# A change to a kernel

A Trainium2 kernel in raw Bass for eight cores. Each change is traced through the code before it is run; then its result is given, and at the end why.

## The inputs

From the reference program:

~~~python
D_MODEL = 1024
BATCH = 8
SEQ = 4096
DEPTH = 1
DA_HEADS = 4
DA_V_DIM = D_MODEL // (2 * DA_HEADS)
DA_HEAD_DIM = DA_V_DIM // 2
A_QK = DA_HEADS * 2 * DA_HEAD_DIM
A_V = DA_HEADS * DA_V_DIM
Q_BLOCK = 128
GLA_HEADS = 4
GLA_DV = D_MODEL // (2 * GLA_HEADS)
GLA_DK = GLA_DV // 2
B_QK = GLA_HEADS * GLA_DK
B_V = GLA_HEADS * GLA_DV
GLA_GATE_RANK = 16
GLA_TAU = 16.0
GLA_CHUNK = 64
RMS_EPS = 1e-6
SPLITS = (A_QK, A_QK, A_V, A_V,
          B_QK, B_QK, B_V, B_V, GLA_GATE_RANK,
          D_MODEL, D_MODEL)
D_IN = sum(SPLITS)
kernel_name = 'hybrid_diffattn_gla_gated_merge'
def setup_inputs(seed: int = 0) -> dict:
    key = jax.random.key(seed)
    ks = jax.random.split(key, 16)
    L = DEPTH
    nrm = jax.random.normal
    f32 = jnp.float32
    return {
        'x': nrm(ks[0], (BATCH, SEQ, D_MODEL), f32),
        'g_pre': 1.0 + 0.05 * nrm(ks[1], (L, D_MODEL), f32),
        'w_in': nrm(ks[2], (L, D_MODEL, D_IN), f32) * D_MODEL ** -0.5,
        'lam_q1': 0.1 * nrm(ks[3], (L, DA_HEAD_DIM), f32),
        'lam_k1': 0.1 * nrm(ks[4], (L, DA_HEAD_DIM), f32),
        'lam_q2': 0.1 * nrm(ks[5], (L, DA_HEAD_DIM), f32),
        'lam_k2': 0.1 * nrm(ks[6], (L, DA_HEAD_DIM), f32),
        'g_sub_a': 1.0 + 0.05 * nrm(ks[7], (L, DA_V_DIM), f32),
        'w_alpha': nrm(ks[8], (L, GLA_GATE_RANK, B_QK), f32) * GLA_GATE_RANK ** -0.5,
        'b_alpha': 0.1 * nrm(ks[9], (L, B_QK), f32),
        'g_sub_b': 1.0 + 0.05 * nrm(ks[10], (L, GLA_DV), f32),
        'w_up_a': nrm(ks[11], (L, A_V, D_MODEL), f32) * A_V ** -0.5,
        'w_up_b': nrm(ks[12], (L, B_V, D_MODEL), f32) * B_V ** -0.5,
        'w_out': nrm(ks[13], (L, D_MODEL, D_MODEL), f32) * D_MODEL ** -0.5,
        'g_post': 1.0 + 0.05 * nrm(ks[14], (L, D_MODEL), f32),
    }
~~~

## The kernel

This version passes the check below. Parts that the changes do not touch are left out, as marked.

~~~python
import math
from contextlib import ExitStack
import numpy as np
import ml_dtypes
import concourse.bass as bass
import concourse.mybir as mybir
from concourse.bass_utils import run_bass_kernel_spmd
F32 = mybir.dt.float32
BF16 = mybir.dt.bfloat16
AF = mybir.ActivationFunctionType
ALU = mybir.AluOpType
AX = mybir.AxisListType
S = 4096
D = 1024
T = 512
NT = S // T
# ... lines 17 to 19 left out
SLOPES = [2.0 ** (-8.0 * (h + 1) / 4) for h in range(4)]
C_QA, C_KA, C_VA, C_ZA, C_QB, C_VB, C_ZB, C_LR, C_GA, C_GB = 0, 512, 1024, 1536, 2048, 2560, 3072, 3584, 3600, 4624
W_QA, W_KA, W_VA, W_ZA, W_QK, W_VB, W_ZB, W_G, W_U, W_O = 0, 1, 2, 3, 4, 5, 6, 7, 11, 13
PLAIN_COL = {W_QA: C_QA, W_KA: C_KA, W_VA: C_VA, W_ZA: C_ZA, W_QK: C_QB, W_VB: C_VB, W_ZB: C_ZB}
# ... lines 24 to 29 stand in the diff
TURN_A = lambda t: 1 <= t < NT - 1
# ... lines 31 to 36 stand in the diff
        self.pool = pool
        self.seq = seq
        self.i = None
        self.users = []
        self.left = 0
# ... lines 42 to 50 stand in the diff
        self.stream = None
        self.work = {}
        self.early_key = None
        self.pools, self.fifo, self.made, self.given, self.base, self.limit = {}, {}, {}, {}, {}, {}
# ... lines 55 to 63 left out
    def at(self, *stream):
        self.stream = stream
    def buf(self, pool):
        self.made[pool] += 1
        return _Buf(pool, self.made[pool] - 1)
    def op(self, alts, fn, reads=(), writes=(), dma=None, nbytes=0, mode=None, atom=None, claim=(), after=(), table=None):
        o = _Op()
        o.alts, o.fn, o.eng = alts, fn, None
        o.is_dma, o.nbytes = dma is not None, nbytes
        o.sem, o.val, o.needs_inc = dma, 0, o.is_dma
        o.idx, o.mode, o.atom, o.table = len(self.ops), mode, atom, table
        o.stream = self.stream
# ... lines 76 to 82 stand in the diff
            if w is not None:
                deps[w.idx] = (w, 0)
        for k in writes:
            for r in self.readers.get(k, ()):
                deps.setdefault(r.idx, (r, 1))
            w = self.last_writer.get(k)
            if w is not None and deps.get(w.idx, (w, 9))[1] != 0:
                deps[w.idx] = (w, 2)
        deps.pop(o.idx, None)
        o.deps = list(deps.values())
        pre = {}
# ... lines 94 to 99 left out
        o.pre = [r for i, r in pre.items() if i not in deps]
# ... lines 101 to 119 left out
    def schedule(self):
        ops = self.ops
        free = dict.fromkeys(ENGS, 0.0)
# ... lines 123 to 144 left out
        def place(pool):
            best, bt = None, 0.0
            late = self.limit[pool] is not None and self.given[pool] >= self.limit[pool]
            for i, b in enumerate(pools[pool][:self.base[pool]] if late else pools[pool]):
                if b is None:
                    return i, 0.0
                if b.left == 0:
                    t = max(u.fin for u in b.users) + SEM_LAT
                    if best is None or t < bt:
                        best, bt = i, t
            return best, bt
        while len(order) < len(ops):
            best = None
            placed = {}
            for e in ENGS:
                ef = free[e]
                for o in avail[e]:
# ... lines 162 to 169 left out
                    for b in o.bufs:
                        if b.i is None:
# ... lines 172 to 177 left out
                            if i is None:
# ... lines 179 to 181 left out
                        else:
                            for u in b.before:
                                if u.fin + SEM_LAT > st:
# ... lines 185 to 193 stand in the diff
            for b in o.bufs:
                if b.i is None:
                    i, _t = place(b.pool)
                    old = pools[b.pool][i]
                    b.before = list(old.users) if old is not None else ()
                    b.i = i
                    pools[b.pool][i] = b
# ... lines 201 to 206 stand in the diff
            occ, tail = o.alts[e]
            if e == "pe" and o.mode != pe_mode:
                st += 0.1
                pe_mode = o.mode
            if e == "act" and o.table is not None and o.table != table:
                st += 1.29
                table = o.table
# ... lines 214 to 220 stand in the diff
            if e == "pe" and o.atom is not None:
                if lock is None:
                    lock, lock_left = o.atom, atoms[o.atom]
# ... lines 224 to 226 left out
            order.append(o)
            for s in o.succ:
                s.nleft -= 1
                if s.nleft == 0:
                    r = 0.0
                    for d, _ in s.deps:
                        if d.eng == "pe" and "pe" in s.alts:
                            t = d.start
                        elif "pe" in s.alts:
                            t = d.fin + 0.11
                        else:
                            t = d.fin + SEM_LAT
                        r = max(r, t)
                    s.ready = r
                    for a in s.alts:
# ... lines 242 to 247 stand in the diff
        for e in ENGS:
            for x in avail[e][:5]:
                print(e, x.idx, [(b.pool, b.seq, b.i) for b in x.bufs])
    def bodies(self, sem_of):
        ops = self.ops
        def waits(o, d, kind):
            if d.is_dma or d.eng != o.eng:
                return True
            return o.eng in ("act", "dve", "pool")
        for o in ops:
# ... lines 258 to 262 left out
        for o in ops:
            if o.is_dma:
                name = o.sem()
                dcnt[name] = dcnt.get(name, 0) + 16
                o.sem, o.val = sem_of(name), dcnt[name]
            elif o.needs_inc:
                cnt[o.eng] += 1
                o.sem, o.val = sem_of(o.eng), cnt[o.eng]
# ... lines 271 to 273 left out
        for n, o in enumerate(ops):
            kn = known[o.eng]
            need = []
            for d in sorted((d for d, kind in o.deps if waits(o, d, kind)), key=lambda d: -at_issue[d.idx][0]):
                if kn.get(id(d.sem), 0) >= d.val:
                    continue
                need.append((d.sem, d.val))
# ... lines 281 to 283 left out
                kn[id(d.sem)] = max(kn.get(id(d.sem), 0), d.val)
            waits_of[o.idx] = need
            at_issue[o.idx] = (n, dict(kn) if o.needs_inc else None)
        def make(eng_name):
            my_ops = [o for o in ops if o.eng == eng_name]
            def body(e):
                for o in my_ops:
                    need = {}
                    for sem, v in waits_of[o.idx]:
                        need[id(sem)] = (sem, max(v, need.get(id(sem), (None, 0))[1]))
# ... lines 294 to 302 left out
def _dve(n, rate=1.0, scalars=0):
    return (0.068 + 0.06 * scalars + n / rate / 960.0, 0.095)
# ... lines 305 to 308 left out
def _build(ntiles=NT):
    nc = bass.Bass("TRN2", target_bir_lowering=False, dynamic_dma_scratch_size=1024)
    def din(name, shape, dt=F32):
        return nc.dram_tensor(name, shape, dt, kind="ExternalInput").ap()
# ... lines 313 to 325 left out
    wsc = nc.dram_tensor("wsc", [NCHUNK, 128, 4096], BF16).ap()
    with ExitStack() as es:
# ... lines 328 to 331 left out
        KT = SB("KT", [128, 4, S], BF16)
        V = SB("V", [128, 4 * NT, 4, 130], BF16)
        NW = 3
        NWX = 2
        vx = V[:, 2 * NT:4 * NT, :, :].rearrange("p g h c -> p (g h c)")
        wbuf = [SB(f"wbuf{i}", [128, 4096], BF16) for i in range(NW)] + [vx[:, i * 4096:(i + 1) * 4096] for i in range(NWX)]
        wlr = SB("wlr", [128, 8, 32], BF16)
        walpha = SB("walpha", [128, 256], BF16)
        xr = [SB(f"xr{i}", [128, 1024], F32) for i in range(2)]
        xa = [SB(f"xa{i}", [128, 1024], F32) for i in range(2)] + xr
        hT = [SB(f"hT{i}", [128, 8, T], BF16) for i in range(2)]
        QT = [SB(f"QT{i}", [128, 4, T], BF16) for i in range(2)]
# ... lines 344 to 374 left out
        eft = SB("eft", [128, 8], F32)
# ... lines 376 to 387 left out
        wlr_st = tmp[1][:, 0:128].rearrange("p (kc c) -> p kc c", kc=8)
        walpha_st = tmp[1][:, 128:384]
        NSTG = 8
        stg = [KT[:, i // 2, 2048 + (i % 2) * 1024:2048 + (i % 2 + 1) * 1024].bitcast(F32) for i in range(NSTG)]
        sqk = SB("sqk", [128, 2, T], BF16)
        block2 = SB("block2", [128, 2, 32], BF16)
        ones = SB("ones", [128, 128], BF16)
        norm = SB("norm", [128, NT + 2], F32)
        okay = SB("okay", [128, 1], BF16)
        flag = SB("flag", [128, 1], mybir.dt.int32)
        qk = PSM("qk", [128, 4, 512], F32)
# ... lines 399 to 406 stand in the diff
            sems = {}
            def sem_of(name):
# ... lines 409 to 420 stand in the diff
                return P.op({"sp": (0.38, 0.0)}, lambda e: e.dma_start(out=fn_out(), in_=src), reads=reads, writes=writes, dma=sem,
                            nbytes=nbytes)
            def copy(out_f, in_f, reads, writes, n, psum=True, bf_in=False, engs=("dve", "act")):
                alts = {}
                if "dve" in engs:
                    alts["dve"] = _dve(n, (2.0 if bf_in else 1.0) if psum else 2.0)
                if "act" in engs:
                    alts["act"] = _act(n, psum)
                if "pool" in engs:
                    alts["pool"] = _pool(n)
                def fn(e):
                    if e is nc.scalar:
                        return e.activation(out=out_f(), in_=in_f(), func=AF.Copy)
                    return e.tensor_copy(out=out_f(), in_=in_f())
# ... lines 435 to 441 stand in the diff
                return P.op(_pe(n), lambda e: e.matmul(out=out_f(), lhsT=lf(), rhs=rf(), start=start, stop=stop, **kw),
                            reads=reads, writes=writes, mode=mode, atom=atom, claim=claim, after=after)
            def transpose(out_f, in_f, reads, writes, after=()):
                return P.op(_pe(128), lambda e: e.transpose(out=out_f(), in_=in_f(), identity=ident[:]), reads=list(reads) + ["ident"],
                            writes=writes, mode="full", after=after)
            consts = ((ident[:], ident_d, "ident", 0), (smalls[:], smalls_d, "smalls", 0),
                      (eft[:], ef_d, "eft", 1), (lamv, lamv_d, "lamv", 1), (tri4[:], tri_d, "tri4", 1),
                      (rmask[:], rmask_d, "rmask", 1), *((walpha_st[32 * j:32 * j + 16, :], w_alpha, f"wast{j}", 1) for j in range(4)),
                      (wlr_st, w_in[:, C_LR:C_LR + 16].rearrange("(kc p) c -> p kc c", p=128), "wlrst", 1), (gpost[:], gpost_d, "gpost", 2))
            for n in range(3):
                P.at((-3, -0.95, -0.3)[n], 0)
                keys = []
                for dst, src, key, m in consts:
                    if m == n:
                        load(lambda dst=dst: dst, src, lambda n=n: f"cst{n}", [key], 60000)
                        keys.append(key)
                for k in keys:
                    P.last_writer[k] = P.ops[-1]
            P.at(-0.95, 0)
            setup = {"lamv": P.buf("tmp"), "w": P.buf("tmp")}
            b_lam, b_w = setup["lamv"], setup["w"]
            b_lam.i, b_w.i = 0, 1
            P.pools["tmp"][0], P.pools["tmp"][1] = b_lam, b_w
            def small(eng, n, fn, reads, writes):
                return P.op({eng: _pool(n) if eng == "pool" else (_act(n) if eng == "act" else _dve(n))}, fn, reads=reads, writes=writes)
# ... lines 467 to 472 left out
            if near:
# ... lines 474 to 504 left out
            small("dve", 128, lambda e: e.tensor_tensor(out=wlr[:, :, 0:16], in0=wlr_st, in1=smalls[:, 0:8].unsqueeze(2).to_broadcast([128, 8, 16]),
                                                        op=ALU.mult), ["wlrst", "smalls", "wlzero", b_w], ["wlr"])
            def fill(t):
                P.at(t, t + 1, "fill")
            converted = set()
            WB = [-0.2] * 3 + [0.5] * 4 + [1.5] * 8
            def piece(w, k, c, src, rearr, scale, skey):
                b = P.buf("stg")
                P.op({"sp": (0.38, 0.0)}, lambda e: e.dma_start(out=stg[b.i] if rearr is None else stg[b.i].rearrange("p (a c) -> p a c", a=rearr), in_=src),
                     writes=[b], dma=lambda: f"stg{b.i}", nbytes=262144, claim=[w])
                def fn(e):
                    dst = wbuf[w.i][:, k * 512:(k + 1) * 512]
# ... lines 517 to 523 stand in the diff
                    P.op({"sp": (0.38, 0.0)}, lambda e: e.dma_start(out=wbuf[w.i][:, :], in_=wsc[c]), reads=[f"wsc{c}"],
                         writes=[(w, k) for k in range(8)], dma=lambda: f"wld{w.i}", nbytes=1 << 20)
                    return w
                converted.add(c)
                for k in range(8):
                    if c in PLAIN_COL:
                        src = w_in[k * 128:(k + 1) * 128, PLAIN_COL[c]:PLAIN_COL[c] + 512]
                        piece(w, k, c, src, None, (scq if c == W_QA else smalls)[:, k:k + 1], ["scq" if c == W_QA else "smalls"])
                    elif c < W_U:
                        j = c - W_G
                        src = w_in[k * 128:(k + 1) * 128, C_GA:C_GA + 2048].rearrange("p (two c) -> p two c", two=2)[:, :, j * 256:(j + 1) * 256]
                        piece(w, k, c, src, 2, smalls[:, k:k + 1], ["smalls"])
                    elif c < W_O:
                        ab, kc, j = k // 4, k % 4, c - W_U
                        src = w_up[ab][kc * 128:(kc + 1) * 128, j * 512:(j + 1) * 512]
                        piece(w, k, c, src, None, scu[:, ab:ab + 1], [f"scu{ab}"])
                    else:
# ... lines 541 to 551 stand in the diff
                       reads if kc in (0, n - 1) else [], [b] + (list(last) if kc == n - 1 else []), mode=mode, claim=claim if kc == 0 else (),
                       after=after if kc == 0 else ())
            def wk(w):
                return [(w, k) for k in range(8)]
            def fm(w, t, col, b, claim=(), after=(), last=()):
                group(b, 8, wk(w) + [f"hT{t % 2}_{s}" for s in range(4)], lambda kc: wbuf[w.i][:, kc * 512 + col:kc * 512 + col + 128],
                      lambda kc: hT[t % 2][:, kc, :], claim=claim, after=after, last=last)
# ... lines 559 to 571 stand in the diff
                    P.op({"dve": _dve(1)}, lambda e, st=st: e.tensor_scalar(out=statA[st.i][:, 1:2], in0=statA[st.i][:, 0:1], scalar1=1.0 / D, scalar2=EPS,
                                                                           op0=ALU.mult, op1=ALU.add), reads=[st], writes=[(st, 1)])
                    P.op({"pool": (0.45, 0.1)}, lambda e, st=st: e.tensor_tensor(out=statA[st.i][:, 2:3], in0=statA[st.i][:, 1:2], in1=mhalf[:, 0:1], op=ALU.pow),
                         reads=[(st, 1), "mhalf"], writes=[(st, 2)])
                    P.op({"dve": _dve(1024, 2.0, 1)}, lambda e, xb=xb, h=h, st=st: e.tensor_scalar(out=hb[h.i][:, :], in0=xa[xb.i][:], scalar1=statA[st.i][:, 2:3],
                                                                                           scalar2=None, op0=ALU.mult),
                         reads=[xb, (st, 2)], writes=[h])
                    if TURN_X(t):
                        turn(lambda s=s: hT[t % 2][:, :, s * 128:(s + 1) * 128], lambda h=h: hb[h.i][:, :], [h], [f"hT{t % 2}_{s}"],
                             lambda h=h: f"th{h.i}", 262144)
                        continue
                    b = P.buf("pg")
                    for kc in range(8):
                        transpose(lambda kc=kc, b=b: ptr(b)[:, kc, :], lambda kc=kc, h=h: hb[h.i][:, kc * 128:(kc + 1) * 128], [h], [b],
                                  after=[f"hT{t % 2}_{s}"])
                    copy(lambda t=t, s=s: hT[t % 2][:, :, s * 128:(s + 1) * 128], lambda b=b: ptr(b), [b], [f"hT{t % 2}_{s}"], 1024, bf_in=True)
# ... lines 588 to 593 left out
            def b_qa(w, t):
                for j in range(4):
                    b = P.buf("pg")
                    fm(w, t, j * 128, b, after=[f"QT{t % 2}_{j}"])
                    copy(lambda j=j: QT[t % 2][:, j, :], lambda b=b: pg[b.i][:], [b], [f"QT{t % 2}_{j}"], 512)
            def b_ka(w, t):
                for j in range(4):
                    b = P.buf("pg")
                    fm(w, t, j * 128, b)
                    copy(lambda j=j: KT[:, j, t * T:(t + 1) * T], lambda b=b: pg[b.i][:], [b], [f"KT{j}_{t}"] + (["stgdone"] if t == 4 else []), 512)
            def b_va(w, t):
                if t == 4:
                    v_ef(1)
# ... lines 607 to 617 stand in the diff
                                            ("sqk", sqk, KT[:, 0:2, t * T:(t + 1) * T], [f"KT{h}_{t}" for h in range(2)])):
                    keys = ["junk0", "junk1"] if key == "sqq" else ["sqk"]
                    P.op({"dve": _dve(1024, 1.0), "act": _act(1024)}, lambda e, dst=dst, src=src: (
                        e.activation(out=dst[:], in_=src, func=AF.Square) if e is nc.scalar else
                        e.tensor_tensor(out=dst[:], in0=src, in1=src, op=ALU.mult)), reads=deps, writes=keys)
                b = P.buf("pg")
                for j in range(4):
                    P.op({"pe": (0.004 if j else 512 / 2400.0 + 0.1, 0.17)}, lambda e, j=j, b=b: e.matmul(
                        out=pg[b.i][32 * j:32 * j + 32, :], lhsT=block2[:, j // 2, :], rhs=(junk, sqk)[j // 2][:, j % 2, :], start=True, stop=True,
                        tile_position=(0, 32 * j)),
                        reads=["junk0", "junk1", "sqk"] + [f"block2{v}{m}" for v in range(2) for m in range(2)] if j == 0 else
                        (["junk0", "junk1", "sqk"] if j == 3 else []), writes=[b], mode="col32", atom=("norm", t))
                P.op({"dve": _dve(512)}, lambda e, b=b: e.tensor_reduce(out=norm[:, t:t + 1], in_=pg[b.i][:, :], axis=AX.X, op=ALU.max),
                     reads=[b], writes=[f"norm{t}"])
            def decide(t):
                P.at(t, t + 1, "norm")
                small("dve", NT, lambda e: e.tensor_reduce(out=norm[:, NT:NT + 1], in_=norm[:, 0:ntiles], axis=AX.X, op=ALU.max),
                      [f"norm{i}" for i in range(ntiles)], ["normx"])
                small("dve", 1, lambda e: e.tensor_scalar(out=okay[:], in0=norm[:, NT:NT + 1], scalar1=NORM_LIMIT, scalar2=None, op0=ALU.is_le),
                      ["normx"], ["okay"])
                b = P.buf("pg")
                mm(lambda b=b: pg[b.i][:, 0:1], ones[:], okay[:], True, True, 1, ["ones", "okay"], [b])
                small("dve", 1, lambda e, b=b: e.tensor_scalar(out=norm[:, NT + 1:NT + 2], in0=pg[b.i][:, 0:1], scalar1=-1.0, scalar2=128.0,
                                                               op0=ALU.mult, op1=ALU.add), [b], ["short"])
                small("dve", 1, lambda e: e.tensor_copy(out=flag[:], in_=norm[:, NT + 1:NT + 2]), ["short"], ["flag"])
# ... lines 643 to 648 stand in the diff
                        ws.append(acquire(c))
                    f(ws[i], t)
                if near:
                    keep = P.stream
                    norms(t)
                    if t == ntiles - 1:
                        decide(t)
                    P.stream = keep
            def stage_za(t):
                w = acquire(W_ZA)
                for s in range(4):
                    silu(w, t, s, szA, "szA")
            def stage_glaproj(t):
                w = acquire(W_VB)
                for s in range(4):
# ... lines 664 to 670 stand in the diff
                        kc = 4 * r + j
                        P.op({"pe": (0.004 if j else 512 / 2400.0 + 0.0025, 0.17)}, lambda e, r=r, j=j, kc=kc, b=b: e.matmul(
                            out=pg[b.i][32 * j:32 * j + 32, :], lhsT=wlr[:, kc, :], rhs=hT[t % 2][:, kc, :], start=r == 0, stop=r == 1,
                            tile_position=(0, 32 * j)),
                            reads=(["wlr"] + [f"hT{t % 2}_{s}" for s in range(4)]) if kc in (0, 7) else [], writes=[b], mode="col32", atom=("lr", t),
                            after=["lrT"] if kc == 0 else [])
                copy(lambda: lrT[:, :], lambda b=b: pg[b.i][:, :], [b], ["lrT"], 512)
                for c in range(2):
                    b = P.buf("pg")
                    mm(lambda b=b: pg[b.i][:], walpha[:, c * 128:(c + 1) * 128], lrT[:, :], True, True, 512, [f"walpha{j}" for j in range(4)] + ["lrT"], [b], after=[f"gl{c}"])
# ... lines 681 to 694 left out
                w = acquire(W_QK)
                for c in range(2):
                    b = P.buf("pg")
                    fm(w, t, c * 128, b, after=[f"qtT{c}", f"gl{c}"])
                    for hh in range(2):
                        p0 = 64 * hh
                        P.op({"dve": _dve(512)}, lambda e, c=c, hh=hh, b=b, p0=p0: e.scalar_tensor_tensor(
                            out=qtT[p0:p0 + 64, c, hh, :], in0=pg[b.i][p0:p0 + 64, :], scalar=0.125, in1=gl[p0:p0 + 64, c, :], op0=ALU.mult,
                            op1=ALU.mult), reads=[b, f"gl{c}"], writes=[f"qtT{c}"])
                for c in range(2):
                    b = P.buf("pg")
# ... lines 706 to 712 stand in the diff
                b = None if TURN_K(t) else P.buf("pg")
                for s in range(0 if TURN_K(t) else 4):
                    for c in range(2):
                        transpose(lambda s=s, c=c, b=b: ptr(b)[:, s * 2 + c, :], lambda s=s, c=c: ktT[:, c, s * 128:(s + 1) * 128],
                                  ["ktT0", "ktT1"], [b], after=["khat0", "khat1"])
                if not TURN_K(t):
                    copy(lambda: khat[:].rearrange("p s c k -> p (s c) k"), lambda b=b: ptr(b), [b], ["khat0", "khat1"], 1024, bf_in=True)
                fill(t)
                w = acquire(W_ZB)
                for s in range(4):
                    silu(w, t, s, szB, "szB")
            def gb_home(t):
                if t == ntiles - 1 and ntiles > 1:
                    return QT[(t + 1) % 2], "gbL", [f"QT{(t + 1) % 2}_{h}" for h in range(4)]
# ... lines 727 to 733 stand in the diff
                    for c in range(2):
                        mm(lambda c=c, bA=bA: pg[bA.i][:, c * 256:(c + 1) * 256], ktT[:, c, sl], qtT[:, c, :, sl], True, True, 256,
                           [f"ktT{c}", f"qtT{c}"], [bA], after=["ATs"])
                    P.op({"dve": _dve(512)}, lambda e, bA=bA: e.tensor_tensor(out=ATs[:], in0=pg[bA.i][:], in1=tri4[:], op=ALU.mult), reads=[bA, "tri4"],
                         writes=["ATs"])
                    bS = P.buf("pg")
                    for c in range(2):
                        mm(lambda c=c, bS=bS: pg[bS.i][:, c * 256:(c + 1) * 256], khat[:, s, c, :], vb[:, s, c * 256:(c + 1) * 256], True, True, 256,
                           [f"khat{c}", f"vb{s}"], [bS], after=["ste0", "ste1"])
                    bO = P.buf("pg")
# ... lines 744 to 783 left out
            def stage_att(t):
# ... lines 785 to 829 left out
                def pv_pair(p):
# ... lines 831 to 834 left out
                    for a in range(2):
                        for kbi, av, off in got:
# ... lines 837 to 839 left out
                            for m in range(2):
                                first = (h, u, a) not in begun
# ... lines 842 to 890 left out
            def gates(t, j, wg):
                for ab in range(2):
                    b = P.buf("pg")
                    ap, keys, claim = tanh_home(t, j, ab)
# ... lines 895 to 899 left out
            def ups(t, j, wu):
                gbh, gbk, _ = gb_home(t)
# ... lines 902 to 913 left out
                for ab, (src, name) in enumerate(((gaT, "gaT"), (gbh, gbk))):
                    b = P.buf("pg")
                    off = ab * 2048 + (j % 4) * 128
                    ap, keys = zs[ab]
                    group(b, 4, [(wu, ab * 4 + kc) for kc in range(4)] + [f"{name}{a}" for a in range(4)],
                          lambda kc, off=off, w=wu: wbuf[w.i][:, off + kc * 512:off + kc * 512 + 128], lambda kc, src=src: src[:, kc, :], after=keys)
# ... lines 920 to 944 left out
            def stage_f(t):
# ... lines 946 to 954 left out
                for s in range(4):
# ... lines 956 to 962 left out
                    for hh in range(2):
                        b, z = P.buf("pg"), P.buf("tmp")
                        zs.append(z)
                        group(b, 8, [f"yT{kc}" for kc in range(8)] + [wo[i][1][2 * k + hh] for i in range(2) for k in range(4)],
                              lambda kc, s=s: yT[:, kc, s * 128:(s + 1) * 128],
                              lambda kc, hh=hh: (wo[kc // 4][0]() if callable(wo[kc // 4][0]) else wo[kc // 4][0])[
# ... lines 969 to 974 left out
                    P.op({"dve": _dve(1)}, lambda e, st=st: e.tensor_tensor(out=statF[st.i][:, 2:3], in0=statF[st.i][:, 0:1], in1=statF[st.i][:, 1:2], op=ALU.add),
                         reads=[(st, 0), (st, 1)], writes=[(st, 2)])
                    P.op({"dve": _dve(1)}, lambda e, st=st: e.tensor_scalar(out=statF[st.i][:, 3:4], in0=statF[st.i][:, 2:3], scalar1=1.0 / D, scalar2=EPS,
                                                                           op0=ALU.mult, op1=ALU.add), reads=[(st, 2)], writes=[(st, 3)])
                    P.op({"pool": (0.45, 0.1)}, lambda e, st=st: e.tensor_tensor(out=statF[st.i][:, 4:5], in0=statF[st.i][:, 3:4], in1=mhalf[:, 0:1], op=ALU.pow),
                         reads=[(st, 3), "mhalf"], writes=[(st, 4)])
                    for hh in range(2):
                        P.op({"dve": _dve(512, 1.0, 1)}, lambda e, hh=hh, xt=xt, st=st, z=zs[hh]: e.scalar_tensor_tensor(
                            out=xt()[:, hh * 512:(hh + 1) * 512], in0=tmp[z.i][:], scalar=statF[st.i][:, 4:5], in1=xt()[:, hh * 512:(hh + 1) * 512],
                            op0=ALU.mult, op1=ALU.add), reads=[zs[hh], (st, 4), xb], writes=[(xb, hh)])
                    P.op({"sp": (0.38, 0.0)}, lambda e, xt=xt, g=g: e.dma_start(out=out[g * 128:(g + 1) * 128, :], in_=xt()[:]),
# ... lines 986 to 1000 stand in the diff
                    P.close("w")
                    P.early_key = None
                if t == ntiles - 1 and ntiles == NT:
                    stage_za(t)
                    stage_glaproj(t)
# ... lines 1006 to 1009 left out
                    P.at(t + 0.4, t + 0.85, "late")
                    wg = None
                    for j in range(4):
                        if j % 2 == 0:
                            wg = acquire(W_G + j // 2)
                        gates(t, j, wg)
# ... lines 1016 to 1026 stand in the diff
                    stage_a(t + 1)
                    fill(t)
# ... lines 1029 to 1036 stand in the diff
        block = es.enter_context(nc.Block())
        def run(name):
            def body(e):
                quick[name](e)
                far = e.value_load(flag[0:1, 0:1])
                with e.If(far != 0):
                    e.drain()
                    e.sem_inc(gate, 1)
                    e.wait_ge(gate, len(ENGS))
# ... lines 1046 to 1095 left out
~~~

## The check

Each version is built for the chip and then run in the instruction-level simulator with its race detector on. The run must end, and the outputs must be finite and agree with the reference within bounds. A version can fail by a data race, a semaphore race, a deadlock, NaN or inf, wrong values, a read of memory that it has not written, or a refusal by the build. The simulator fills memory that was never written with NaN and refuses most reads of bytes that still belong to an earlier tile.

## Change 1, to the kernel above

~~~diff
--- before.py
+++ after.py
@@ -24,6 +24,7 @@
 NCHUNK = 15
 EXP_SHIFT = 20.0
 NORM_LIMIT = 134.0
+ROUNDS = 4
 TURN_X = lambda t: t >= 2
 TURN_K = lambda t: t >= 1
 TURN_B = lambda t: t >= 1
@@ -31,6 +32,7 @@
 REACH = [int((104.0 + 2 * 137.0 / 8 + 127 * s) / (128 * s)) for s in SLOPES]
 ENGS = ("pe", "act", "dve", "pool", "sp")
 SEM_LAT = 0.15
+DMA_US = {1 << 20: 2.8, 1 << 19: 1.55, 1 << 18: 0.9}
 class _Buf:
     __slots__ = ("pool", "seq", "i", "users", "left", "before")
     def __init__(self, pool, seq):
@@ -42,9 +44,10 @@
         self.before = ()
 class _Op:
     __slots__ = ("eng", "alts", "fn", "deps", "bufs", "is_dma", "sem", "val", "needs_inc", "prio", "idx", "mode", "atom", "table",
-                 "stream", "pre", "nleft", "succ", "start", "fin", "ready", "nbytes")
+                 "stream", "pre", "nleft", "succ", "start", "fin", "ready", "nbytes", "due", "heirs")
 class _Prog:
-    def __init__(self):
+    def __init__(self, due=None):
+        self.due = due
         self.ops = []
         self.last_writer = {}
         self.readers = {}
@@ -76,7 +79,8 @@
         o.prio = self.work.get(o.stream, 0.0)
         if "pe" in alts:
             self.work[o.stream] = o.prio + alts["pe"][0]
-        o.succ, o.start, o.fin, o.ready = [], 0.0, 0.0, 0.0
+        o.succ, o.start, o.fin, o.ready, o.heirs = [], 0.0, 0.0, 0.0, []
+        o.due = None if self.due is None else self.due[o.idx]
         deps = {}
         for k in reads:
             w = self.last_writer.get(k)
@@ -185,9 +189,9 @@
                                     st = u.fin + SEM_LAT
                     if not ok:
                         continue
-                    key = (st, o.prio, o.idx)
+                    key = (st, o.prio if e == "pe" or o.due is None else o.due, o.idx)
                     if best is None or key < best[:3]:
-                        best = (st, o.prio, o.idx, o, e)
+                        best = (*key, o, e)
             if best is None: self.report(avail)
             assert best is not None, ("stuck", len(order), [(e, [x.idx for x in avail[e]][:5]) for e in ENGS])
             st, _, _, o, e = best
@@ -201,6 +205,8 @@
                     self.given[b.pool] += 1
                 if b.before:
                     o.deps.extend((u, 1) for u in b.before)
+                    for u in b.before:
+                        u.heirs.append(o)
                 b.left -= 1
             for a in o.alts:
                 avail[a].remove(o)
@@ -214,7 +220,7 @@
             o.eng, o.start = e, st
             free[e] = st + occ
             if o.is_dma:
-                dma_free = max(dma_free, free[e]) + o.nbytes / 300e3
+                dma_free = max(dma_free, free[e]) + DMA_US.get(o.nbytes, o.nbytes / 290e3)
                 o.fin = dma_free + 1.8
             else:
                 o.fin = free[e] + tail
@@ -242,6 +248,17 @@
                         avail[a].append(s)
         self.ops = order
         self.span = max(o.fin for o in order)
+    def needs(self):
+        due = {}
+        end = self.span
+        for o in reversed(self.ops):
+            d = end
+            for s in o.succ + o.heirs:
+                lag = 0.11 if "pe" in s.alts else SEM_LAT
+                d = min(d, (s.start if s.eng == "pe" else due[s.idx]) - lag)
+            occ, tail = o.alts[o.eng]
+            due[o.idx] = d - (o.fin - o.start)
+        return due
     def report(self, avail):
         for nm, bs in self.pools.items():
             print(nm, [(b.seq, b.left, b.users[0].idx) if b else None for b in bs], "given", self.given[nm])
@@ -399,8 +416,8 @@
         acc = [PSM(f"acc{i}", [128, 512], F32) for i in range(2)]
         NPG = 2
         pg = [PSM(f"pg{i}", [128, 512], F32) for i in range(NPG)]
-        def program(tag, near):
-            P = _Prog()
+        def program(tag, near, due=None, dry=False):
+            P = _Prog(due)
             for nm, n in (("pg", NPG), ("w", NW), ("xa", 2), ("xr", 2), ("hb", 2), ("tmp", NTMP), ("PT", NPT), ("oaf", NO), ("otmp", 2),
                           ("statA", NST), ("statF", NST), ("statB", NST), ("statE", NST), ("stg", NSTG), ("gatedB", 2)):
                 P.pool(nm, n, nm not in ("pg", "tmp"), {"w": NWX, "xa": 2, "hb": 4}.get(nm, 0))
@@ -409,12 +426,13 @@
                 if name not in sems:
                     sems[name] = es.enter_context(nc.semaphore(f"s{tag}_{name}"))
                 return sems[name]
-            for nm in ENGS:
-                sem_of(nm)
-            for nm in (["cst0", "cst1", "cst2"] + [f"stg{i}" for i in range(NSTG)] + [f"wld{i}" for i in range(NW + NWX)] + [f"wst{i}" for i in range(NW + NWX)]
-                       + [f"xa{i}" for i in range(4)] + [f"xr{i}" for i in range(2)] + [f"sxr{i}" for i in range(2)] + [f"sxa{i}" for i in range(2)] + ["ko0", "ko1"]
-                       + [f"th{i}" for i in range(6)] + ["tk0", "tk1", "tb0", "tb1"] + [f"ta{i}" for i in range(4)]):
-                sem_of(nm)
+            if not dry:
+                for nm in ENGS:
+                    sem_of(nm)
+                for nm in (["cst0", "cst1", "cst2"] + [f"stg{i}" for i in range(NSTG)] + [f"wld{i}" for i in range(NW + NWX)] + [f"wst{i}" for i in range(NW + NWX)]
+                           + [f"xa{i}" for i in range(4)] + [f"xr{i}" for i in range(2)] + [f"sxr{i}" for i in range(2)] + [f"sxa{i}" for i in range(2)] + ["ko0", "ko1"]
+                           + [f"th{i}" for i in range(6)] + ["tk0", "tk1", "tb0", "tb1"] + [f"ta{i}" for i in range(4)]):
+                    sem_of(nm)
             def ptr(b):
                 return pg[b.i][:, :].bitcast(BF16).rearrange("p (n c) -> p n c", c=128)
             def load(fn_out, src, sem, writes, nbytes, reads=()):
@@ -435,7 +453,7 @@
                 return P.op(alts, fn, reads=reads, writes=writes)
             def turn(out_f, in_f, reads, writes, sem, nbytes):
                 return P.op({"sp": (0.6, 0.0)}, lambda e: e.dma_start_transpose(out=out_f(), in_=in_f()), reads=reads, writes=writes, dma=sem,
-                            nbytes=2 * nbytes)
+                            nbytes=2 * nbytes - 1)
             def mm(out_f, lhsT, rhs, start, stop, n, reads, writes, mode="full", atom=None, claim=(), after=(), **kw):
                 lf = lhsT if callable(lhsT) else (lambda: lhsT)
                 rf = rhs if callable(rhs) else (lambda: rhs)
@@ -517,7 +535,7 @@
                     if e is nc.scalar:
                         return e.activation(out=dst, in_=stg[b.i], func=AF.Copy, scale=scale)
                     return e.tensor_scalar(out=dst, in0=stg[b.i], scalar1=scale, scalar2=None, op0=ALU.mult)
-                P.op({"dve": _dve(512, 2.0, 1), "act": (0.6, 0.115), "pool": (1.2, 0.05)}, fn, reads=[b, "stgdone"] + skey, writes=[(w, k)])
+                P.op({"dve": _dve(512, 2.0, 1), "act": (0.6, 0.115), "pool": (1.7, 0.05)}, fn, reads=[b, "stgdone"] + skey, writes=[(w, k)])
             def acquire(c):
                 w = P.buf("w")
                 if c in converted:
@@ -541,11 +559,17 @@
                         kc, hh = (c - W_O) * 4 + k // 2, k % 2
                         src = w_out[kc * 128:(kc + 1) * 128, hh * 512:(hh + 1) * 512]
                         piece(w, k, c, src, None, 0.5, [])
+                if c <= W_VA:
+                    held.append((c, w))
+                else:
+                    store(c, w)
+                return w
+            held = []
+            def store(c, w, gate=()):
                 keep, P.stream = P.stream, (WB[c], WB[c] + 1)
-                P.op({"sp": (0.38, 0.0)}, lambda e: e.dma_start(out=wsc[c], in_=wbuf[w.i][:, :]), reads=[(w, k) for k in range(8)],
+                P.op({"sp": (0.38, 0.0)}, lambda e: e.dma_start(out=wsc[c], in_=wbuf[w.i][:, :]), reads=[(w, k) for k in range(8)] + list(gate),
                      writes=[f"wsc{c}"], dma=lambda: f"wst{w.i}", nbytes=1 << 20)
                 P.stream = keep
-                return w
             def group(b, n, reads, lhs, rhs, count=512, claim=(), after=(), out_f=None, last=(), mode="full"):
                 for kc in range(n):
                     mm(out_f or (lambda: pg[b.i][:, :]), lambda kc=kc: lhs(kc), lambda kc=kc: rhs(kc), kc == 0, kc == n - 1, count,
@@ -559,13 +583,13 @@
             def tm(w, t, s, b, claim=(), after=()):
                 group(b, 8, wk(w) + [f"hT{t % 2}_{s}"], lambda kc: hT[t % 2][:, kc, s * 128:(s + 1) * 128],
                       lambda kc: wbuf[w.i][:, kc * 512:(kc + 1) * 512], claim=claim, after=after)
-            def stage_a(t):
+            def stage_a(t, gate=()):
                 P.at(t - 0.6, t - 0.15, "a") if t > 1 else P.at((-2, -0.5)[t], (-1, -0.3)[t], "a")
                 for s in range(4):
                     g = 4 * t + s
                     xb, h, st = P.buf("xa"), P.buf("hb"), P.buf("statA")
                     load(lambda xb=xb: xa[xb.i][:], x[g * 128:(g + 1) * 128, :], lambda xb=xb: f"xa{xb.i}", [xb], 524288,
-                         reads=[f"gates{t - 2}"] if t >= 2 else [])
+                         reads=[f"gates{t - 2}"] if t >= 2 else list(gate))
                     P.op({"act": (1.04, 0.02)}, lambda e, xb=xb, h=h, st=st: e.activation(out=hb[h.i][:, :], in_=xa[xb.i][:], func=AF.Square,
                                                                                                accum_out=statA[st.i][:, 0:1]),
                          reads=[xb], writes=[h, st])
@@ -607,11 +631,12 @@
                 for s in range(4):
                     b = P.buf("pg")
                     tm(w, t, s, b)
-                    g = 4 * t + s
-                    P.op({"dve": _dve(512)}, lambda e, g=g, b=b: e.tensor_tensor(
-                        out=V[:, g, :, 0:128], in0=pg[b.i][:].rearrange("p (h c) -> p h c", h=4),
-                        in1=eft[:, (g % 2) * 4:(g % 2) * 4 + 4].unsqueeze(2).to_broadcast([128, 4, 128]), op=ALU.mult),
-                        reads=[b, "eft", f"Vef{g // (2 * NT)}{g % 2}"], writes=[f"V{g}"])
+                    v_out(4 * t + s, lambda b=b: pg[b.i][:], b)
+            def v_out(g, src, key):
+                P.op({"dve": _dve(512)}, lambda e: e.tensor_tensor(
+                    out=V[:, g, :, 0:128], in0=src().rearrange("p (h c) -> p h c", h=4),
+                    in1=eft[:, (g % 2) * 4:(g % 2) * 4 + 4].unsqueeze(2).to_broadcast([128, 4, 128]), op=ALU.mult),
+                    reads=[key, "eft", f"Vef{g // (2 * NT)}{g % 2}"], writes=[f"V{g}"])
             def norms(t):
                 P.at(t, t + 1, "norm")
                 for key, dst, src, deps in (("sqq", junk, QT[t % 2][:, 0:2, :], [f"QT{t % 2}_{h}" for h in range(2)]),
@@ -643,6 +668,34 @@
                 P.op({"sp": (0.05, 0.0)}, lambda e: None, reads=["flag"], writes=["flagsp"])
                 for en in ("pe", "act", "dve", "pool"):
                     P.op({en: (0.05, 0.0)}, lambda e: None, reads=["flag"], writes=[f"flag{en}"])
+            def opening(ws):
+                for i, c in enumerate((W_QA, W_KA, W_VA)):
+                    w = acquire(c)
+                    ws.append(w)
+                    if i == 1:
+                        pgs = [P.buf("pg") for _ in range(2)]
+                        homes = [(lambda a=a: acc[a][:, :], f"acc{a}") for a in range(2)] + [(lambda b=b: pg[b.i][:, :], b) for b in pgs]
+                    else:
+                        homes = [(lambda j=j: qk[:, j, :], f"qk{j // 2}") for j in range(4)]
+                    for kc in range(8):
+                        for j in range(4):
+                            if i < 2:
+                                lhs, rhs = (lambda w=w, kc=kc, j=j: wbuf[w.i][:, kc * 512 + j * 128:kc * 512 + (j + 1) * 128]), (lambda kc=kc: hT[0][:, kc, :])
+                            else:
+                                lhs, rhs = (lambda kc=kc, j=j: hT[0][:, kc, j * 128:(j + 1) * 128]), (lambda w=w, kc=kc: wbuf[w.i][:, kc * 512:(kc + 1) * 512])
+                            mm(homes[j][0], lhs, rhs, kc == 0, kc == 7, 512, [(w, kc)] + ([f"hT0_{s}" for s in range(4)] if kc == 0 else []), [homes[j][1]])
+                    for j in range(4):
+                        src, key = homes[j]
+                        if i == 0:
+                            copy(lambda j=j: QT[0][:, j, :], src, [key], [f"QT0_{j}"], 512)
+                        elif i == 1:
+                            copy(lambda j=j: KT[:, j, 0:T], src, [key], [f"KT{j}_0"], 512)
+                        else:
+                            v_out(j, src, key)
+                if near:
+                    keep = P.stream
+                    norms(0)
+                    P.stream = keep
             def stage_batt(t, ws):
                 for i, (c, f) in enumerate(((W_QA, b_qa), (W_KA, b_ka), (W_VA, b_va))):
                     if i == len(ws):
@@ -664,7 +717,7 @@
                     b = P.buf("pg")
                     tm(w, t, s, b, after=[f"vb{s}"])
                     copy(lambda s=s: vb[:, s, :], lambda b=b: pg[b.i][:], [b], [f"vb{s}"], 512)
-                P.at(*((t + 0.15, t + 0.3) if t == ntiles - 1 else (t + 0.5, t + 0.7)), "g")
+                P.at(*{ntiles - 1: (t + 0.15, t + 0.3), 1: (t + 0.05, t + 0.15)}.get(t, (t + 0.5, t + 0.7)), "g")
                 b = P.buf("pg")
                 for r in range(2):
                     for j in range(4):
@@ -706,7 +759,7 @@
                     fm(w, t, 256 + c * 128, b, after=[f"ktT{c}", f"cum{c}"])
                     P.op({"dve": _dve(512)}, lambda e, c=c, b=b: e.tensor_tensor(out=ktT[:, c, :], in0=pg[b.i][:], in1=cum[:, c, :], op=ALU.mult),
                          reads=[b, f"cum{c}"], writes=[f"ktT{c}"])
-                P.at(*((t + 0.3, t + 0.35) if t == ntiles - 1 else (t + 0.7, t + 0.75)), "k")
+                P.at(*{ntiles - 1: (t + 0.3, t + 0.35), 1: (t + 0.2, t + 0.25)}.get(t, (t + 0.7, t + 0.75)), "k")
                 if TURN_K(t):
                     for c in range(2):
                         turn(lambda c=c: khat[:, :, c, :], lambda c=c: ktT[:, c, :], [f"ktT{c}"], [f"khat{c}"], lambda c=c: f"tk{c}", 131072)
@@ -727,7 +780,7 @@
                 return gbT, "gbT", []
             def stage_gla(t):
                 gbh, gbk, gbw = gb_home(t)
-                P.at(*((t + 0.35, t + 0.8) if t == ntiles - 1 else (t + 0.75, t + 1)), "c")
+                P.at(*{ntiles - 1: (t + 0.35, t + 0.8), 0: (t + 0.75, t + 1.2)}.get(t, (t + 0.75, t + 1)), "c")
                 for s in range(4):
                     sl = slice(s * 128, (s + 1) * 128)
                     bA = P.buf("pg")
@@ -986,15 +1039,16 @@
                          reads=[xb, (xb, 0), (xb, 1)], writes=[f"out{g}"], dma=lambda xb=xb, kind=kind: f"s{kind}{xb.i}", nbytes=524288)
             P.early_key = True
             stage_a(0)
-            if ntiles > 1:
-                stage_a(1)
+            ws = []
+            P.at(-1, -0.5, "b")
+            opening(ws)
+            stage_a(1, [(ws[1], 7)])
             P.close("xa")
             P.close("hb")
-            ws = []
-            for t in (0, 1):
-                if t < ntiles:
-                    P.at((-1, -0.3)[t], (-0.4, 0)[t], "b")
-                    stage_batt(t, ws)
+            for c, w in held:
+                store(c, w, ["hT1_3"])
+            P.at(-0.3, 0, "b")
+            stage_batt(1, ws)
             for t in range(ntiles + 1):
                 fill(t)
                 if t == 2:
@@ -1016,11 +1070,14 @@
                     continue
                 if t < ntiles:
                     stage_za(t)
+                if t == 1:
+                    stage_glaproj(t)
                 if t > 0:
                     stage_e(t - 1, 4 if t == ntiles == NT else 0)
                     stage_f(t - 1)
                 if t < ntiles:
-                    stage_glaproj(t)
+                    if t != 1:
+                        stage_glaproj(t)
                     stage_gla(t)
                     stage_att(t)
                 if 1 <= t and t + 1 < ntiles:
@@ -1029,8 +1086,14 @@
                     stage_batt(t + 1, [])
             P.op({"sp": (0.05, 0.0)}, lambda e: None, reads=[f"out{g}" for g in range(4 * ntiles)] + [f"wsc{c}" for c in range(NCHUNK)], writes=["end"])
             P.schedule()
-            return P, P.bodies(sem_of)
-        first, quick = program("n", True)
+            return P, None if dry else P.bodies(sem_of)
+        due, shortest = None, None
+        for _ in range(ROUNDS):
+            trial, _none = program("n", True, due, True)
+            if shortest is None or trial.span < shortest[0]:
+                shortest = trial.span, due
+            due = trial.needs()
+        first, quick = program("n", True, shortest[1])
         rest, full = program("f", False)
         _build.span, _build.full_span = first.span, rest.span
         gate = es.enter_context(nc.semaphore("s_gate"))
~~~

### Trace

1. The diff, in order.
 - `ROUNDS`, `DMA_US`, `_Op.due/heirs`, `_Prog(due)`: host-side scheduling inputs only.
 - `schedule`: the key for non-PE engines uses `due`, and `heirs` are recorded at slot handover. The DMA time model changes, and `needs()` is new.
 - `program(..., due, dry)`: a dry call creates no semaphores and no bodies. `turn` passes `2 * nbytes - 1`, and the Pool cost of a piece is 1.7.
 - `acquire`: stores of chunks 0, 1 and 2 go into `held`. `store` takes a gate.
 - `stage_a(t, gate)`; `v_out` is factored out; `opening` writes to `qk`, `acc0/1` and two `pg`.
 - Stream ranges change for tiles 0 and 1 in "g", "k" and "c".
 - Main sequence: `stage_a(0)`, `opening`, `stage_a(1)`, held stores, `stage_batt(1)`. `stage_glaproj(1)` moves before `stage_e(0)`.
 - Three or four dry trials of "n", then the real one.

2. Does the new key break the selection? `best = (*key, o, e)` has five fields and `st, _, _, o, e = best` unpacks five. The comparison `key < best[:3]` is between triples ending in the unique `o.idx`. An operation with two engines has equal triples for both only if the starts tie, and the strict `<` keeps the first. Legal.

3. Can `needs()` meet a missing entry? It walks `reversed(self.ops)`, with `self.ops = order`. Every `s` in `o.succ` became available only after `s.nleft` reached 0, so it stands later in `order`. Heirs are appended when the later operation is placed, so they also stand later. Thus `due[s.idx]` exists. `self.due[o.idx]` in the next round needs equal numbering. `program("n", True, ...)` traces the same Python each time, `converted`, `held` and `ws` are local to it, and nothing printed depends on `due` at trace time. Numbers match.

4. Does a dry trial leave traces in the kernel? The `fn` lambdas are run only by bodies, and `P, None if dry else P.bodies(sem_of)` skips them. `trial, _none` unpacks a pair. DMA semaphores are named in `bodies`, so `sem_of` is not called. `_build.span` comes from the real run. With four rounds the chosen `due` may be None, which the `None` test in `op` handles.

5. Could due-ordering deadlock the engines? Each engine emits its operations in the global `order`, which is topological over dependencies and slot handovers (`o.deps.extend((u, 1) ...)`). A wait therefore names only operations earlier in the order. No cycle arises. A greedy dead end in slots would hit `assert best is not None`; step 9 looks at that.

6. PSUM of `opening`. Homes for QA are `qk[:, j, :]`, j=0..3, four banks; KA uses `acc0`, `acc1` and two `pg`; VA uses `qk` again. Every group owns a bank of 2 KiB, so interleaving j inside kc lets no `start` clear another open group: the Trainium skill says a first matmul clears the whole bank on the written quadrants. kc=0 starts and kc=7 stops for each j.
 Key `qk0` covers j=0,1: the QA copies of j=0 and j=1 both read `qk0`, whose last writer is kc=7, j=1, after all earlier PE work on both banks. VA's first write to `qk0` depends on both copies as readers. The pair `qk1` repeats this for j=2,3. `pg` homes go by buffer. No two engines meet in one bank here.
 Whether `stage_att` uses the names `qk0/qk1` and `acc0/acc1` stands in left-out lines; this is not decidable from the printed code.

7. The shorter read lists. A matmul reads `(w, kc)` each time, but `hT0_s` only at kc=0. Is a write of `hT[0]` by `stage_a(2)` possible while kc=7 still reads? The x loads of tile 2 read `gates0`, and the transpose writes of `hT0_s` wait on every registered reader, including the later `fm`, `tm` and gate groups of tile 0, which register kc=7. Those matmuls sit later on PE, and the skill states that matmuls start and complete in program order. Their streams begin at 0 or later against −1 for `opening`, and QA, KA and VA outputs feed the tile. The scheduler chooses the PE order, so this rests partly on priority, yet the hT0 overwrite comes a tile later. Weights are covered per kc: the conversion of piece kc writes `(w, k)` and the matmul reads it.

8. Output shapes. QA: lhsT is 128 weight columns, rhs `hT[0][:, kc, :]` is 512 wide, out [128,512] → `QT[0][:, j, :]`. KA → `KT[:, j, 0:512]`, away from `stg`, which starts at column 2048. VA: lhsT is tokens j*128, rhs 512 columns, and `v_out(j)` multiplies into `V[:, j]`, groups 0–3; the weight slots in `V` begin at group 16. `Vef00` and `Vef01` are the names used before for g=0..3. DVE reads one PSUM tensor plus SBUF `eft`, legal. The keys `QT0_j`, `KT{j}_0` and `V{g}` match `b_qa`, `b_ka` and the old write.

9. `pg` holding. KA takes both slots of `pg` (NPG = 2). Could another holder of one slot need KA? Before it come only tile-0 transposes, released by their copies into `hT0_s`. Tile-1 transposes need x loads gated on `(ws[1], 7)`, a conversion that needs `stg` and no `pg`; their copies go to `hT1`. `norms(0)` needs `KT0_0`, so it cannot start until acc0's group has finished, and its four matmuls need the squares and `block2`. Nothing holds a slot while waiting on KA.

10. The gates. `[(ws[1], 7)]` makes the x load a user of the KA weight slot, whose `i` is set because the load depends on its piece. `held` stores read `hT1_3`, made by `stage_a(1)`, which is traced before the loop. Chain: KA conversion → x loads → hT1_3 → stores: no return path. The stores are the writers of `wsc0..2` and are traced before any `acquire` that reloads them; `stage_batt(1, ws)` has `len(ws) == 3` and reloads nothing. Slots of QA, KA and VA cannot be reused before their store, since it is a counted user. `wst{w.i}` has one store in flight per slot.

11. `close("xa")` and `close("hb")` still follow `stage_a(1)`, so eight tiles may use the extra slots. Could an `hb` extra alias a buffer that `opening` writes? Those homes are left out. `xa` extras are `xr`, not touched by `opening`.

12. `stage_glaproj(1)` before `stage_e(0)`. It writes `vb`, `lrT`, `gl`, `qtT`, `ktT`, `khat` and `szB` for tile 1. Their tile-0 readers in `stage_gla(0)` are traced earlier, so WAR edges exist. `stage_e(0)` reads `gaT` and `gbT`, which glaproj does not write; `stage_gla(1)` still follows. Could the gates of tile 0 write a tanh into a glaproj buffer through `tanh_home(t, j, ab)`? That body is left out. The last tile already runs `stage_glaproj(t)` before `gates(t, ...)`, and `tanh_home` takes `t`, so this is open rather than shown. `stage_glaproj` ends under `fill(t)`, so the stream for `stage_e` is what it was. The `w` order now asks QK(1) before G; QK(1) waits on gla(0), which takes no `w`.

13. `decide(7)` reads `norm0`, written by `norms(0)` in `opening` under `near`; the far program skips both. `opening` restores the stream after `norms(0)`.

14. Weighing: no printed line gives a fault. The riskiest access is VA's reuse of `qk` over QA, closed by the shared keys `qk{j // 2}`. The open points are the unseen homes of tanh and `hb` and the key names in `stage_att`; a fault there would most likely show as wrong values or a race. The forecast is a pass.

Verdict before the run: it passes the check (chance of passing: 73 in 100).

### Result

The version read memory that it had not written, or went out of bounds.

~~~text
RuntimeError: Attempt to read data for sbuf tensor sb_ident (id: 60) accessed memory that's uninitialized
~~~

## Trying a fix

The message says that `sb_ident` was read while uninitialized. `ident` and `smalls` load in group 0 on the shared semaphore `cst0`; then `P.last_writer[k] = P.ops[-1]` makes the `smalls` load stand for both keys. That is sound only if `smalls` is issued last. Counts follow schedule order: `dcnt` gives the first load 16 and the second 32. The new key sorts SP by `due`. The `ident` load has no successor, so `needs()` gives it the span's end less its duration; it is issued after `smalls`. Readers then wait for 16, the count of `smalls`. Group 1, represented by `wlrst`, has the same slip. A repair must keep issue order inside every group. Clearing `due` on these loads restores the tie on `prio`, broken by `idx`; separate semaphores would also change every wait on a constant.

~~~diff
--- before.py
+++ after.py
@@ -473,4 +473,5 @@
                     if m == n:
                         load(lambda dst=dst: dst, src, lambda n=n: f"cst{n}", [key], 60000)
+                        P.ops[-1].due = None
                         keys.append(key)
                 for k in keys:
~~~

Loads of one group have equal `prio` and no dependencies, so `idx` puts `smalls` and `wlrst` last; their counts again cover 2 and 9 loads. No semaphore or byte is added. Their `prio`, likely negative, now competes with other operations' `due`, so all three groups probably go out early. The remaining risk is a second fault in the moved stages, such as an unseen home behind `tanh_home` or a key in `stage_att`; a pass is likelier. Chance of passing: 77 in 100.

The patched version passed the check.

The pass confirms that issue order inside a constant group was the fault; the patched version was not run on a chip. It cures the fault by restoring the tie on `prio` that `idx` breaks, and gives up `due` ordering for the 12 constant loads. "A repair must keep issue order" is too strong: naming each real writer with its own semaphore would serve. "Every wait" is false too: `gpost` is already alone on `cst2`.

## Why change 1 failed

One load may stand for a group on a shared semaphore only if its count is the group's total. By the code, `dcnt` counts in scheduled order. Before the change, the tie on `o.prio` broken by `o.idx` protected these lines. A chip would be harmed: the reader may run before the load, and the Trainium skill says only a DMA's full increment shows its data landed.

The trace in hindsight. Step 5 is true but too narrow: "Each engine emits its operations in the global `order`, which is topological over dependencies". That rules out deadlock, but not a race: safety also needs every recorded dependency to cover the operation that really writes the bytes. No step visited the unchanged `consts` loop. Step 3 checked that `due` entries exist, not what value an operation without successors gets: `d = end`, the latest of all.

Comparing the old key `(st, o.prio, o.idx)` with the new one, then asking which printed code needs SP's order, would have shown the fault.

Step 1's "Three or four dry trials" is loose: `range(ROUNDS)` makes four. Step 14's "no printed line gives a fault" is false: the `consts` loop is printed in the kernel, and together with the new key it gives the fault. In step 9, "it cannot start until acc0's group has finished" is too strong for `norms(0)`: its `sqq` squares need only `QT0_0` and `QT0_1`. They take no `pg` slot, so this does not bear on the fault.

To carry over. When a change reorders a scheduler's issue on a DMA queue, look for code that lets one load stand for several on a shared semaphore, and check that the stand-in still gets the last count. Check too what priority an operation without recorded successors receives.
